# A change to a kernel

A Trainium2 kernel in raw Bass for eight cores. Each change is traced through the code before it is run; then its result is given, and at the end why.

## The reference

~~~python
import math
import jax, jax.numpy as jnp
from jax import lax
import numpy as np
D_MODEL = 1024
BATCH = 4
SEQ = 4096
DEPTH = 2
D_MIX = D_MODEL
N_MIXERS = 4
D_GROUP = D_MIX // N_MIXERS
HEADS_PER_MIXER = 4
HEAD_DIM = D_GROUP // HEADS_PER_MIXER
CHUNK = 128
CONF_KERNEL = 31
POOL_WINDOWS = (2, 4, 8, 16)
SHORT_KERNEL = 3
N_EXPERTS = 16
N_EXPERT_GROUPS = 4
EXPERTS_PER_GROUP = N_EXPERTS // N_EXPERT_GROUPS
TOP_K = 2
D_EXPERT = 512
D_IN_GMLP = 2 * D_GROUP
D_IN_CONF = 2 * D_GROUP
D_IN_POOL = D_GROUP
D_IN_SCONV = 3 * D_GROUP
D_IN = D_IN_GMLP + D_IN_CONF + D_IN_POOL + D_IN_SCONV
ALPHA = (2 * DEPTH) ** 0.25
BETA = (8 * DEPTH) ** -0.25
LN_EPS = 1e-5
RMS_EPS = 1e-6
kernel_name = "hybrid_gmlp_conformer_pool_shortconv_sharedrouter_moe"
def layer_norm(x, g, b):
    xf = x.astype(jnp.float32)
    mu = jnp.mean(xf, -1, keepdims=True)
    var = jnp.mean(jnp.square(xf - mu), -1, keepdims=True)
    y = (xf - mu) * lax.rsqrt(var + LN_EPS)
    return (y * g.astype(jnp.float32) + b.astype(jnp.float32)).astype(x.dtype)
def group_rms_norm(y, g):
    B_, S_, _ = y.shape
    yf = y.astype(jnp.float32).reshape(B_, S_, N_MIXERS, D_GROUP)
    yf = yf * lax.rsqrt(jnp.mean(jnp.square(yf), -1, keepdims=True) + RMS_EPS)
    return (yf.reshape(B_, S_, D_MIX) * g.astype(jnp.float32)).astype(y.dtype)
def causal_depthwise_conv(x, w):
    K, C = w.shape
    return lax.conv_general_dilated(
        x, w[:, None, :].astype(x.dtype), window_strides=(1,),
        padding=[(K - 1, 0)], dimension_numbers=('NWC', 'WIO', 'NWC'),
        feature_group_count=C)
def spatial_gating_mixer(z, ln_g, ln_b, w_s, b_s):
    u, v = jnp.split(z, 2, axis=-1)
    v = layer_norm(v, ln_g, ln_b)
    B_, S_, _ = v.shape
    v = v.reshape(B_, S_ // CHUNK, CHUNK, HEADS_PER_MIXER, HEAD_DIM)
    mask = jnp.tril(jnp.ones((CHUNK, CHUNK), dtype=bool))
    w = jnp.where(mask, w_s, 0).astype(v.dtype)
    s = jnp.einsum('hts,bnshd->bnthd', w, v) + b_s.T[:, :, None].astype(v.dtype)
    return u * s.reshape(B_, S_, D_GROUP)
def conformer_conv_mixer(z, dw_w, dw_b, ln_g, ln_b, pw):
    a, g = jnp.split(z, 2, axis=-1)
    h = a * jax.nn.sigmoid(g)
    h = causal_depthwise_conv(h, dw_w) + dw_b.astype(h.dtype)
    h = jax.nn.silu(layer_norm(h, ln_g, ln_b))
    return h @ pw
def multiscale_pool_mixer(z, w_grp, scale):
    B_, S_, _ = z.shape
    G = len(POOL_WINDOWS)
    zg = z.astype(jnp.float32).reshape(B_, S_, G, HEAD_DIM)
    csum = jnp.pad(jnp.cumsum(zg, axis=1), ((0, 0), (1, 0), (0, 0), (0, 0)))
    windows = jnp.array(POOL_WINDOWS, dtype=jnp.int32)
    t = jnp.arange(S_, dtype=jnp.int32)[:, None]
    lo_idx = jnp.maximum(t + 1 - windows, 0)
    window_sum = csum[:, 1:] - csum[:, lo_idx, jnp.arange(G)]
    count = jnp.minimum(t + 1, windows).astype(jnp.float32)
    pooled = (window_sum / count[None, :, :, None] - zg).astype(z.dtype)
    y = jnp.einsum('bsgd,gde->bsge', pooled, w_grp).reshape(B_, S_, D_GROUP)
    return y * scale
def short_gated_conv_mixer(z, conv_w):
    b_gate, c_gate, h = jnp.split(z, 3, axis=-1)
    return b_gate * causal_depthwise_conv(c_gate * h, conv_w)
def hybrid_mixer(x, w_in, gm_ln_g, gm_ln_b, gm_w_s, gm_b_s, cf_dw_w, cf_dw_b,
                 cf_ln_g, cf_ln_b, cf_pw, pool_w, pool_scale, sc_w, mix_norm_g, w_o):
    z = x @ w_in
    o1 = D_IN_GMLP
    o2 = o1 + D_IN_CONF
    o3 = o2 + D_IN_POOL
    z_a, z_b, z_c, z_d = z[..., :o1], z[..., o1:o2], z[..., o2:o3], z[..., o3:]
    y = jnp.concatenate([
        spatial_gating_mixer(z_a, gm_ln_g, gm_ln_b, gm_w_s, gm_b_s),
        conformer_conv_mixer(z_b, cf_dw_w, cf_dw_b, cf_ln_g, cf_ln_b, cf_pw),
        multiscale_pool_mixer(z_c, pool_w, pool_scale),
        short_gated_conv_mixer(z_d, sc_w),
    ], axis=-1)
    return group_rms_norm(y, mix_norm_g) @ w_o
def grouped_moe(x, router_w, router_b, w_gate, w_up, w_down):
    B_, S_, D = x.shape
    xt = x.reshape(-1, D)
    logits = (xt @ router_w).astype(jnp.float32)
    sel = logits + router_b.astype(jnp.float32)
    grp = sel.reshape(-1, N_EXPERT_GROUPS, EXPERTS_PER_GROUP)
    grp_score = lax.top_k(grp, TOP_K)[0].sum(-1)
    best = jnp.argmax(grp_score, axis=-1)
    in_group = (jnp.arange(N_EXPERTS) // EXPERTS_PER_GROUP)[None, :] == best[:, None]
    masked = jnp.where(in_group, sel, -jnp.inf)
    _, idx = lax.top_k(masked, TOP_K)
    gates = jax.nn.softmax(jnp.take_along_axis(logits, idx, axis=-1), axis=-1)
    dense_gates = (jax.nn.one_hot(idx, N_EXPERTS, dtype=jnp.float32) * gates[..., None]).sum(1)
    y = jnp.zeros(xt.shape, jnp.float32)
    for e in range(N_EXPERTS):
        h = jax.nn.silu(xt @ w_gate[e]) * (xt @ w_up[e])
        y = y + dense_gates[:, e:e + 1] * (h @ w_down[e]).astype(jnp.float32)
    return y.astype(x.dtype).reshape(B_, S_, D)
def setup_inputs(seed: int = 0) -> dict:
    key = jax.random.key(seed)
    ks = jax.random.split(key, 24)
    L = DEPTH
    def nrm(k, shape, scale):
        return jax.random.normal(k, shape, jnp.float32) * scale
    return {
        "x": nrm(ks[0], (BATCH, SEQ, D_MODEL), 1.0),
        "w_in": nrm(ks[1], (L, D_MODEL, D_IN), D_MODEL ** -0.5),
        "gm_ln_g": 1.0 + nrm(ks[2], (L, D_GROUP), 0.02),
        "gm_ln_b": nrm(ks[3], (L, D_GROUP), 0.02),
        "gm_w_s": nrm(ks[4], (L, HEADS_PER_MIXER, CHUNK, CHUNK), CHUNK ** -0.5),
        "gm_b_s": 1.0 + nrm(ks[5], (L, HEADS_PER_MIXER, CHUNK), 0.02),
        "cf_dw_w": nrm(ks[6], (L, CONF_KERNEL, D_GROUP), CONF_KERNEL ** -0.5),
        "cf_dw_b": nrm(ks[7], (L, D_GROUP), 0.02),
        "cf_ln_g": 1.0 + nrm(ks[8], (L, D_GROUP), 0.02),
        "cf_ln_b": nrm(ks[9], (L, D_GROUP), 0.02),
        "cf_pw": nrm(ks[10], (L, D_GROUP, D_GROUP), D_GROUP ** -0.5),
        "pool_w": nrm(ks[11], (L, len(POOL_WINDOWS), HEAD_DIM, HEAD_DIM), HEAD_DIM ** -0.5),
        "pool_scale": 1.0 + nrm(ks[12], (L, D_GROUP), 0.02),
        "sc_w": nrm(ks[13], (L, SHORT_KERNEL, D_GROUP), SHORT_KERNEL ** -0.5),
        "mix_norm_g": 1.0 + nrm(ks[14], (L, D_MIX), 0.02),
        "w_o": nrm(ks[15], (L, D_MIX, D_MODEL), BETA * D_MIX ** -0.5),
        "ln1_g": 1.0 + nrm(ks[16], (L, D_MODEL), 0.02),
        "ln1_b": nrm(ks[17], (L, D_MODEL), 0.02),
        "router_w": nrm(ks[18], (D_MODEL, N_EXPERTS), D_MODEL ** -0.5),
        "router_b": nrm(ks[19], (N_EXPERTS,), 0.01),
        "exp_w_gate": nrm(ks[20], (L, N_EXPERTS, D_MODEL, D_EXPERT), D_MODEL ** -0.5),
        "exp_w_up": nrm(ks[21], (L, N_EXPERTS, D_MODEL, D_EXPERT), D_MODEL ** -0.5),
        "exp_w_down": nrm(ks[22], (L, N_EXPERTS, D_EXPERT, D_MODEL), BETA * D_EXPERT ** -0.5),
        "ln2_g": 1.0 + nrm(ks[23], (L, D_MODEL), 0.02),
        "ln2_b": nrm(jax.random.fold_in(ks[23], 1), (L, D_MODEL), 0.02),
    }
def reference(x, w_in, gm_ln_g, gm_ln_b, gm_w_s, gm_b_s, cf_dw_w, cf_dw_b, cf_ln_g,
              cf_ln_b, cf_pw, pool_w, pool_scale, sc_w, mix_norm_g, w_o, ln1_g, ln1_b,
              router_w, router_b, exp_w_gate, exp_w_up, exp_w_down, ln2_g, ln2_b):
    for l in range(DEPTH):
        m = hybrid_mixer(x, w_in[l], gm_ln_g[l], gm_ln_b[l], gm_w_s[l], gm_b_s[l],
                         cf_dw_w[l], cf_dw_b[l], cf_ln_g[l], cf_ln_b[l], cf_pw[l],
                         pool_w[l], pool_scale[l], sc_w[l], mix_norm_g[l], w_o[l])
        x = layer_norm(ALPHA * x + m, ln1_g[l], ln1_b[l])
        f = grouped_moe(x, router_w, router_b, exp_w_gate[l], exp_w_up[l], exp_w_down[l])
        x = layer_norm(ALPHA * x + f, ln2_g[l], ln2_b[l])
    return x
~~~

## The kernel

This version passes the check below. Parts that the changes do not touch are left out, as marked.

~~~python
from contextlib import ExitStack
import numpy as np
import concourse.bass as bass
import concourse.mybir as mybir
from concourse.bass_utils import run_bass_kernel_spmd
F32 = mybir.dt.float32
BF16 = mybir.dt.bfloat16
I32 = mybir.dt.int32
ALU = mybir.AluOpType
AF = mybir.ActivationFunctionType
AX = mybir.AxisListType
_DSZ = {F32: 4, BF16: 2, I32: 4}
L = 2
D = 1024
NCORES = 8
SEQ = 4096
TM = 2048
HALO = 128
T = TM + HALO
NT = T // 128
NE = 16
DE = 512
ALPHA = float((2 * L) ** 0.25)
LN_EPS = 1e-5
RMS_EPS = 1e-6
NB = 512
XNB = 512
XBLOCKS = [(0, 128)] + [(128 + i * XNB, XNB) for i in range(TM // XNB)]
MBLOCKS = [(0, 128)] + [(128 + i * NB, NB) for i in range(TM // NB)]
XOFF = []
_o = 0
for (_t0, _nb) in XBLOCKS:
    XOFF.append(_o)
    _o += 8 * _nb
XT_COLS = _o
# ... lines 36 to 41 stand in the diff
PP_CLG = 64
PP_CLB = 66
PP_PSC = 68
PP_SCW = 70
PP_MG = 76
# ... lines 47 to 88 left out
class Dram:
    def __init__(self, ap, name):
        self.ap = ap
        self.name = name
        self.entries = {}
    def rows(self, a, c):
        return Ref(self.ap, self, (0, 1, a, c))
# ... lines 96 to 100 left out
LAT = {"pe": 0.2, "act": 0.06, "dve": 0.06, "pool": 0.1, "sp": 0.05}
# ... lines 102 to 106 left out
def _cost(E, w, r):
    n = max(_free(x) for x in list(w) + list(r)) if E.name != "pe" else _free(w[0])
# ... lines 109 to 116 left out
def _bytes(w, r):
    rf = (list(r) + list(w))[0] if not w else w[0]
    n = 128
    for x in (list(w) + list(r)):
        if isinstance(x.buf, Dram):
            continue
        n = 128 * (x.box[3] - x.box[2])
        if x.ap.dtype == BF16:
            n *= 2
        break
    return n
class Op:
    __slots__ = ("E", "fn", "w", "r", "dma", "cost", "lat", "preds", "succs", "npred", "prio", "ready", "fin", "tab")
    def __init__(self, E, fn, w, r, dma, cost, lat, tab=None):
        self.E, self.fn, self.w, self.r, self.dma, self.cost, self.lat, self.tab = E, fn, w, r, dma, cost, lat, tab
def _link(ops):
# ... lines 133 to 136 left out
    for n, op in enumerate(ops):
        if op.dma is not None:
            members.setdefault(op.dma[0], []).append(n)
            if op.dma[2] == 0:
                for k in members.pop(op.dma[0]):
                    last[k] = n
    for n, op in enumerate(ops):
# ... lines 144 to 152 left out
        if op.dma is not None:
            key = op.dma[0]
# ... lines 155 to 157 left out
        for wf in op.w:
            lst = state.setdefault(id(wf.buf), [])
            lst[:] = [e for e in lst if not _cov(wf.box, e[0])]
            lst.append((wf.box, n, True))
        for rf in op.r:
            state.setdefault(id(rf.buf), []).append((rf.box, n, False))
        for k in list(pre):
            if pre[k] and k in last and k < last[k] < n:
                pre[last[k]] = 1
        op.preds = pre
def arrange(ops, hop=0.12, dma_gbs=270.0):
    _link(ops)
    N = len(ops)
    for op in ops:
        op.succs = []
    for n, op in enumerate(ops):
        for k in op.preds:
            ops[k].succs.append(n)
        op.npred = len(op.preds)
        op.ready = 0.0
    for n in range(N - 1, -1, -1):
        op = ops[n]
        best = 0.0
        for s in op.succs:
            if ops[s].prio > best:
                best = ops[s].prio
        op.prio = best + op.cost + op.lat + hop
# ... lines 185 to 187 left out
    for n, op in enumerate(ops):
        free.setdefault(op.E.name, 0.0)
        pool.setdefault(op.E.name, [])
        if op.npred == 0:
            pool[op.E.name].append(n)
# ... lines 193 to 197 left out
    while done < N:
        bt, be = None, None
        for e in free:
            if not pool[e]:
                continue
            if e not in first:
                first[e] = min(ops[n].ready for n in pool[e])
# ... lines 205 to 209 left out
        for k in pool[e]:
            o = ops[k]
# ... lines 212 to 219 left out
        op = ops[n]
# ... lines 221 to 226 left out
        if op.dma is not None:
            b = op.dma[1]
# ... lines 229 to 234 left out
        order.append(n)
        done += 1
        for s in op.succs:
            o = ops[s]
            kind = o.preds[n]
# ... lines 240 to 259 left out
class Emitter:
    def __init__(self, nc, sems):
# ... lines 262 to 267 left out
        self.sp = Eng("sp", nc.sync)
# ... lines 269 to 271 left out
        self.rec = None
        self.prog = None
        self.spans = []
        self.plan = []
    def flush(self):
        ops, self.prog = self.prog, None
        order, starts, span = arrange(ops)
        self.spans.append(span)
        self.plan.append([(ops[n], starts[n]) for n in order])
        for n in order:
            o = ops[n]
            if o.dma is not None:
                self._dma(o.E, o.fn, o.dma[0], o.w, o.r, o.dma[2])
# ... lines 285 to 319 left out
    def replay(self, rec):
        rec()
    def op(self, E, fn, w=(), r=(), tab=None):
        if self.rec is not None:
            self.rec.append(lambda: self.op(E, fn, w, r, tab))
            return None
        if self.prog is not None:
            self.prog.append(Op(E, fn, tuple(w), tuple(r), None, _cost(E, w, r), LAT[E.name], tab))
            return None
        self._waits(E, self._collect(E, r, w, False))
        ins = fn(E.e)
        E.ticket += 1
        ins.then_inc(self.sems[E.sem], 1)
        self._record(r, w, E.sem, E.ticket)
        self.n_inst += 1
        return ins
    def dma(self, E, out, in_, semkey, w=(), r=(), group_left=0):
        self._dma(E, lambda e: e.dma_start(out=out, in_=in_), semkey, w, r, group_left)
    def scatter(self, out, idx, in_, semkey, w=(), r=(), group_left=0):
        self._dma(self.pool, lambda e: e.indirect_dma_start(
            out=out, out_offset=bass.IndirectOffsetOnAxis(ap=idx, axis=0), in_=in_, in_offset=None),
            semkey, w, r, group_left)
    def gather(self, out, in_, idx, semkey, w=(), r=(), group_left=0):
        self._dma(self.pool, lambda e: e.indirect_dma_start(
            out=out, out_offset=None, in_=in_, in_offset=bass.IndirectOffsetOnAxis(ap=idx, axis=0)),
            semkey, w, r, group_left)
    def branch_in(self, tag, bufs):
        engs = [self.pe, self.act, self.dve, self.pool, self.sp]
        saved = [(E.sem, E.ticket, dict(E.seen)) for E in engs], [(b, dict(b.entries)) for b in bufs]
        for E in engs:
# ... lines 350 to 352 left out
    def branch_out(self, tag, saved, dkeys):
        engs = [self.pe, self.act, self.dve, self.pool, self.sp]
        for E in engs:
            for X in engs:
                if X.ticket and E.seen.get(X.sem, 0) < X.ticket:
                    E.e.wait_ge(self.sems[X.sem], X.ticket)
            for k in dkeys:
                if self.dma_count.get(k, 0) and E.seen.get(k, 0) < self.dma_count[k]:
                    E.e.wait_ge(self.sems[k], self.dma_count[k])
        for E, (sk, tk, seen) in zip(engs, saved[0]):
            E.sem, E.ticket, E.seen = sk, tk, seen
        for b, ent in saved[1]:
            b.entries = ent
    def _dma(self, E, start, semkey, w, r, group_left):
        if self.rec is not None:
            self.rec.append(lambda: self._dma(E, start, semkey, w, r, group_left))
            return None
        if self.prog is not None:
            self.prog.append(Op(E, start, tuple(w), tuple(r), (semkey, _bytes(w, r), group_left),
                                1.0 if E.name == "pool" else 0.1, 2.0))
            return None
        self._waits(E, self._collect(E, r, w, True))
        ins = start(E.e)
        c = self.dma_count.get(semkey, 0) + 16
        self.dma_count[semkey] = c
        ins.then_inc(self.sems[semkey], 16)
        self._record(r, w, semkey, c + 16 * group_left)
        self.n_inst += 1
        return ins
def build(n_layers=L, stop=None):
    nc = bass.Bass("TRN2", target_bir_lowering=False, dynamic_dma_scratch_size=8192)
    def din(name, shape):
        return nc.dram_tensor(name, list(shape), F32, kind="ExternalInput").ap()
    x_d = din("x", [T, D])
    ident_d = din("ident", [128, 128])
    maskT_d = din("maskT", [128, 128])
    rcfix_d = din("rcfix", [128, 32])
    invw_d = din("invw", [128, 2])
    hflag_d = din("hflag", [128, 1])
    vmask_d = din("vmask", [128, 1])
    rbb_d = din("rbb", [128, NE])
    ebase_d = din("ebase", [128, NE])
    trash_d = din("trash", [128, 2 * NT])
    pp_d = din("pp", [L, 128, NPP])
    bc3_d = din("bc3", [L, 128, 768])
    lnp_d = din("lnp", [L, 128, 4096])
    gmwT_d = din("gmwT", [L, 128, 512])
    pbd_d = din("pbd", [L, 256, 128])
    w_in_d = din("w_in", [L, D, 2048])
    w_o_d = din("w_o", [L, D, D])
    cf_pw_d = din("cf_pw", [L, 256, 256])
    rw_d = din("router_w", [D, NE])
    wg_d = din("exp_w_gate", [L, NE, D, DE])
    wu_d = din("exp_w_up", [L, NE, D, DE])
    wd_d = din("exp_w_down", [L, NE, DE, D])
    out_d = nc.dram_tensor("out", [TM, D], F32, kind="ExternalOutput").ap()
    xgD = Dram(nc.dram_tensor("xg", [NSLOT + 2 * T, D], BF16, kind="Internal").ap(), "xg")
    ygD = [Dram(nc.dram_tensor("yg%d" % l, [NSLOT, D], F32, kind="Internal").ap(), "yg%d" % l) for l in range(L)]
    with ExitStack() as st:
        allbufs = [xgD] + ygD
        def sb(name, F, dt=F32, P=128):
            h = st.enter_context(nc.sbuf_tensor("s_" + name, [P, F], dt))
            bf = Buf(h, name, P, F, dt)
            allbufs.append(bf)
            return bf
        def ps(name, F, dt=F32):
            h = st.enter_context(nc.psum_tensor(name, [128, F], dt))
            bf = Buf(h, name, 128, F, dt)
# ... lines 421 to 427 stand in the diff
        for l in range(L):
            semnames += [k + "_f%d" % l for k in ("pe", "act", "dve", "pool", "sp",
                                                  "dwg0", "dwu0", "dwd0", "dwg1", "dwu1", "dwd1")]
        sems = {k: st.enter_context(nc.semaphore(k)) for k in semnames}
        em = Emitter(nc, sems)
        em.prog = []
        PE, ACT, DVE, POOL, SP = em.pe, em.act, em.dve, em.pool, em.sp
        xtok = sb("xtok", NT * D)
        xT = sb("xT", XT_COLS, BF16)
        wbuf = sb("wbuf", 24576, BF16)
# ... lines 438 to 448 left out
        rbb = sb("rbb", NE)
# ... lines 450 to 452 left out
        rwb = sb("rwb", 8 * NE, BF16)
# ... lines 454 to 459 left out
        scrb = sb("scrb", 5632, BF16)
# ... lines 461 to 466 left out
        xbs = [(lambda a=0, c=D, k=k: scrb(1536 + k * D + a, 1536 + k * D + c)) for k in range(4)]
        rb = sb("rb", 10 * 64)
        gov = sb("gov", NT * NE)
        geff = sb("geff", 2 * NT)
        gai = sb("gai", 2 * NT, I32)
        sci = sb("sci", 2 * NT, I32)
        trash = sb("trash", 2 * NT)
        ebase = sb("ebase", NE)
# ... lines 475 to 478 left out
        xgS = [(lambda a, c, k=k: xT(k * CT * D + a, k * CT * D + c)) for k in range(2)]
        xgT = [(lambda a, c, k=k: xT((2 + k) * CT * D + a, (2 + k) * CT * D + c)) for k in range(2)]
        ybs = [View(xT, 4 * CT * D + k * 2 * D, F32, D) for k in range(2)] + [View(yT, k * 2 * D, F32, D) for k in range(2)]
        ygs = [(lambda a=0, c=D, k=k: scr(k * D + a, k * D + c)) for k in range(4)] + ybs[2:]
# ... lines 483 to 503 left out
        def ts(E, out, a, s1, op0, s2=None, op1=None):
# ... lines 505 to 527 left out
        def xloc(t0):
            if t0 < 128:
                return 0, t0
            return 1 + (t0 - 128) // XNB, (t0 - 128) % XNB
        def xT_tok(t0, n, kc):
            xb_, c0 = xloc(t0)
            nbx = XBLOCKS[xb_][1]
            assert c0 + n <= nbx
            return xT(XOFF[xb_] + kc * nbx + c0, XOFF[xb_] + kc * nbx + c0 + n)
        def xtile(i, f0=0, f1=D):
            return xtok(i * D + f0, i * D + f1)
        def pipeline(items, stages):
            n, m = len(items), len(stages)
            for step in range(n + m - 1):
                for k in range(m - 1, -1, -1):
                    idx = step - k
                    if 0 <= idx < n:
                        stages[k](idx, items[idx])
        def SMT(i, a, c):
            return sm(i * 17 + a, i * 17 + c)
        def ln_stages(goff, ring0=0):
            def sA(r, i):
                for c in range(2):
                    em.op(DVE, lambda e, c=c: e.bn_stats(out=SMT(i, c * 6, c * 6 + 6).ap, in_=xtile(i, c * 512, (c + 1) * 512).ap),
                          w=[SMT(i, c * 6, c * 6 + 6)], r=[xtile(i, c * 512, (c + 1) * 512)])
# ... lines 553 to 558 left out
            def sC(r, i):
                act(xtile(i), xtile(i), AF.Identity, bias=SMT(i, 16, 17), scale=SMT(i, 15, 16))
            def sD(r, i):
                tt(POOL, xtile(i), xtile(i), lnp(goff, goff + D), ALU.mult)
                tt(POOL, xtile(i), xtile(i), lnp(goff + D, goff + 2 * D), ALU.add)
            return [sA, sB, sC, sD]
        def xT_stages(scale0=None, alpha_after=False, pt_fixed=None):
            def sE(r, i):
                xb = xbs[r % 4]
                if scale0 is not None and i == 0:
                    act(xb(), xtile(i), AF.Identity, scale=scale0)
                elif alpha_after:
                    act(xb(), xtile(i), AF.Identity, scale=1.0 / ALPHA)
                else:
                    cpy(ACT, xb(), xtile(i))
            def sF(r, i):
                xb = xbs[r % 4]
                pT = pTs[r % 2 if pt_fixed is None else pt_fixed]
                for kc in range(8):
                    em.op(PE, lambda e, kc=kc: e.transpose(out=pT(kc * 128, (kc + 1) * 128).ap, in_=xb(kc * 128, (kc + 1) * 128).ap,
                                                    identity=identb().ap),
                          w=[pT(kc * 128, (kc + 1) * 128)], r=[xb(kc * 128, (kc + 1) * 128), identb()])
            def sG(r, i):
                pT = pTs[r % 2 if pt_fixed is None else pt_fixed]
                b, c0 = xloc(i * 128)
                nb = XBLOCKS[b][1]
                dst = xT(XOFF[b], XOFF[b] + 8 * nb).v(
                    lambda ap: ap.rearrange("p (k t) -> p k t", k=8)[:, :, c0:c0 + 128])
                src = pT().v(lambda ap: ap.rearrange("p (k t) -> p k t", k=8))
                cpy(ACT, dst, src)
            return [sE, sF, sG]
        def rms_group(yf, nb, gcol, c0):
            sq = S(TM0 + 2, 0, nb)
            for j in range(2):
                act(sq, yf[j], AF.Square)
                mm(B[4](0, nb), ones(), sq, j == 0, j == 1)
            ve = S(TM0 + 1, 0, nb)
            ts(DVE, ve, B[4](0, nb), 1.0 / 256.0, ALU.mult, RMS_EPS, ALU.add)
# ... lines 597 to 608 stand in the diff
        em.op(DVE, lambda e: e.memset(ones().ap, 1.0), w=[ones()])
# ... lines 610 to 623 stand in the diff
                       w=[wbuf(16384 + q * 4096, 16384 + (q + 1) * 4096)], group_left=1 - q)
        def load_layer_params(l):
            lst = [(SP, ppb(), pp_d[l]), (SP, bc3(), bc3_d[l]), (SP, lnp(), lnp_d[l, :, 0:2048]), (SP, wmS(), gmwT_d[l])]
            n = len(lst)
            for k, (E, rf, d) in enumerate(lst):
                em.dma(E, rf.ap, d, "dpar", w=[rf], group_left=n - 1 - k)
            em.dma(POOL, pwb().ap.rearrange("p (k n) -> p k n", k=2),
                   cf_pw_d[l].rearrange("(k p) n -> p k n", p=128), "dparp", w=[pwb()], group_left=1)
            em.dma(POOL, pbd().ap.rearrange("p (k n) -> p k n", k=2),
                   pbd_d[l].rearrange("(k p) n -> p k n", p=128), "dparp", w=[pbd()], group_left=0)
            ts(DVE, lnp(), lnp(), ALPHA, ALU.mult)
            tt(DVE, wmT().v(lambda ap: ap.rearrange("p (h t) -> p h t", h=4)),
               wmS().v(lambda ap: ap.rearrange("p (h t) -> p h t", h=4)),
               maskT().v(lambda ap: ap.rearrange("p (o t) -> p o t", o=1).to_broadcast([128, 4, 128])), ALU.mult)
        def load_expert(l, e, tag=""):
            s = e % 2
            base = s * 12288
            em.dma(POOL, wbuf(base, base + 4096).ap.rearrange("p (k n) -> p k n", k=8),
                   wg_d[l, e].rearrange("(k p) n -> p k n", p=128), "dwg%d%s" % (s, tag), w=[wbuf(base, base + 4096)])
            em.dma(POOL, wbuf(base + 4096, base + 8192).ap.rearrange("p (k n) -> p k n", k=8),
                   wu_d[l, e].rearrange("(k p) n -> p k n", p=128), "dwu%d%s" % (s, tag), w=[wbuf(base + 4096, base + 8192)])
            em.dma(POOL, wbuf(base + 8192, base + 12288).ap.rearrange("p (k n) -> p k n", k=4),
# ... lines 646 to 654 stand in the diff
        dgi = [0]
        pre_e0 = [False]
        def zbank():
            b = B[2 + zrot[0] % 2]
            zrot[0] += 1
            return b
        def zmm(bank, t0, nb, col0):
            for kc in range(8):
                mm(bank(0, nb), win(kc, col0, col0 + 128), xT_tok(t0, nb, kc), kc == 0, kc == 7)
        def finish_dump():
            for i in range(1, NT):
                em.dma(SP, out_d[(i - 1) * 128:i * 128, :], xtile(i).ap, "dout", r=[xtile(i)])
            SP.e.wait_ge(sems["dout"], em.dma_count["dout"])
# ... lines 668 to 671 left out
        for l in range(n_layers):
# ... lines 673 to 677 left out
            def G_section(b):
                t0, nb = MBLOCKS[b]
                tiles = list(range(t0 // 128, (t0 + nb) // 128))
                state_only = last and b == 0 and stop is None
                GS = 292
                def g_bufs(r):
# ... lines 684 to 689 left out
                    vb = lambda a, c: scrb(1024 + a, 1024 + c)
                    return pUV, pS_, sl, u_sb, vn, yg, q, vb, pTs[1]
                def g0(r, i):
                    pUV = g_bufs(r)[0]
                    for kc in range(8):
                        mm(pUV(), xT_tok(i * 128, 128, kc), win(kc, 0, 512), kc == 0, kc == 7)
# ... lines 696 to 736 left out
                def g9(r, i):
                    pT = g_bufs(r)[8]
                    c0 = i * 128 - t0
# ... lines 740 to 744 left out
            def CPS_section(b):
                t0, nb = MBLOCKS[b]
# ... lines 747 to 884 left out
            def O0_section(b):
                t0, nb = MBLOCKS[b]
                tiles = list(range(t0 // 128, (t0 + nb) // 128))
                for r, i in enumerate(tiles):
                    c0 = i * 128 - t0
# ... lines 890 to 896 left out
            def A_section(b):
                t0, nb = MBLOCKS[b]
                tiles = list(range(t0 // 128, (t0 + nb) // 128))
                pipeline(tiles, ln_stages(0) + xT_stages(alpha_after=True, pt_fixed=0))
            def R_section(b):
                t0, nb = MBLOCKS[b]
# ... lines 903 to 954 left out
                for t in range(nt):
                    if t == 0:
                        cpy(DVE, ac(0, NE), cum)
                    else:
                        tt(DVE, ac(t * NE, (t + 1) * NE), ac((t - 1) * NE, t * NE), mka((t - 1) * NE, t * NE), ALU.add)
                tt(DVE, cum, ac(n - NE, n), mka(n - NE, n), ALU.add)
# ... lines 961 to 989 left out
                tt(DVE, gov(i0 * NE, (i0 + nt) * NE), eq1, eq2, ALU.add)
                for t in range(nt):
                    for k in range(2):
                        c = k * NT + i0 + t
                        m = c
                        em.scatter(xgD.ap, sci(c, c + 1).ap, xbs[t]().ap, "dsc", w=[xgD.rows(m, m + 1)],
                                   r=[xbs[t](), sci(c, c + 1)], group_left=2 * nt - 1 - (2 * t + k))
                if b == len(MBLOCKS) - 1:
                    mm(col(128, NE), onesb(), cum, True, True)
                    rmax(m1.v(lambda ap: ap[:, 0:1]), col(128, NE), NE)
                    ts(DVE, flag(), m1.v(lambda ap: ap[:, 0:1]), float(CAP), ALU.is_gt)
            def recorded(fn, *a):
                em.rec = []
                fn(*a)
                r_, em.rec = em.rec, None
                return r_
            def interleave(ra, rb):
                na, nb_ = len(ra), len(rb)
                out, ia, ib = [], 0, 0
                while ia < na or ib < nb_:
                    if ib >= nb_ or (ia < na and ia * nb_ <= ib * na):
                        out.append(ra[ia]); ia += 1
                    else:
                        out.append(rb[ib]); ib += 1
                return out
            nblk = len(MBLOCKS)
            skip0 = last and stop is None
            if skip0:
                CPS_section(0)
            fb = 1 if skip0 else 0
            G_section(fb)
            CPS_section(fb)
            O0_section(fb)
# ... lines 1023 to 1028 stand in the diff
                        em.replay(rec)
                    O0_section(b + 1)
                    pass
                else:
                    for rec in ra:
                        em.replay(rec)
# ... lines 1035 to 1037 left out
            em.dma(SP, lnp().ap, lnp_d[l, :, 2048:4096], "dln2", w=[lnp()])
            load_expert(l, 0)
            load_expert(l, 1)
            yg = ygD[l]
            def x_load(e):
                s = e % 2
                em.dma(SP, xgS[s](0, CT * D).ap.rearrange("p (j d) -> p j d", j=CT),
                       xgD.ap[e * CAP:(e + 1) * CAP, :].rearrange("(j p) d -> p j d", p=128), "dxg%d" % s,
                       w=[xgS[s](0, CT * D)], r=[xgD.rows(0, 1000)])
            def x_turn(e, j):
                s = e % 2
                pT = pTs[j % 2]
                for kc in range(8):
                    src = xgS[s](j * D + kc * 128, j * D + (kc + 1) * 128)
                    dst = pT(kc * 128, (kc + 1) * 128)
                    em.op(PE, lambda e_, src=src, dst=dst: e_.transpose(out=dst.ap, in_=src.ap, identity=identb().ap),
                          w=[dst], r=[src, identb()])
                dst = xgT[s](0, CT * D).v(
# ... lines 1056 to 1062 left out
            for e_ in range(NE):
                s = e_ % 2
                base = s * 12288
                hb0 = s * 4 * CAP
                for fc in range(4):
                    pG = B[(fc % 2) * 2]
                    pU = B[(fc % 2) * 2 + 1]
                    for (pX, w0) in ((pG, base), (pU, base + 4096)):
                        for kc in range(8):
                            mm(pX(0, CAP), wbuf(w0 + kc * 512 + fc * 128, w0 + kc * 512 + (fc + 1) * 128),
                               xgT[s](kc * CAP, (kc + 1) * CAP), kc == 0, kc == 7)
                    sg = SG(fc % 2, CAP)
                    act(sg, pG(0, CAP), AF.Silu)
                    tt(DVE, scrb(hb0 + fc * CAP, hb0 + (fc + 1) * CAP), sg, pU(0, CAP), ALU.mult)
                    if e_ + 1 < NE and fc >= 1:
                        x_turn(e_ + 1, fc - 1)
                if e_ + 2 < NE:
                    x_load(e_ + 2)
                for j in range(CT):
                    yb = ybs[yi % 4]
                    for nh in range(2):
                        pY = B[4 + nh]
                        for fc in range(4):
                            mm(pY(), scrb(hb0 + fc * CAP + j * 128, hb0 + fc * CAP + (j + 1) * 128),
                               wbuf(base + 8192 + fc * 1024 + nh * 512, base + 8192 + fc * 1024 + (nh + 1) * 512),
                               fc == 0, fc == 3)
                        cpy(DVE, yb(nh * 512, (nh + 1) * 512), pY())
                    r0 = e_ * CAP + j * 128
                    em.dma(SP, yg.ap[r0:r0 + 128, :], yb().ap, "dy%d" % (yi % 4), w=[yg.rows(r0, r0 + 128)], r=[yb()])
                    yi += 1
                if e_ + 2 < NE:
                    load_expert(l, e_ + 2)
            em.flush()
            for E in (PE, ACT, DVE, POOL, SP):
# ... lines 1097 to 1100 left out
            with nc.If(over != 0):
                saved = em.branch_in(tag, allbufs)
                tl = list(range(1 if last else 0, NT))
                pipeline(tl, xT_stages(alpha_after=True))
# ... lines 1105 to 1107 left out
                for e_ in range(NE):
                    base = (e_ % 2) * 12288
                    for b, (t0, nb) in enumerate(XBLOCKS):
# ... lines 1111 to 1113 left out
                        for fc in range(4):
                            pG = B[(fc % 2) * 2]
                            pU = B[(fc % 2) * 2 + 1]
                            for (pX, w0) in ((pG, base), (pU, base + 4096)):
                                for kc in range(8):
                                    mm(pX(0, nb), wbuf(w0 + kc * 512 + fc * 128, w0 + kc * 512 + (fc + 1) * 128),
                                       xT_tok(t0, nb, kc), kc == 0, kc == 7)
                            sg = SG(fc % 2, nb)
                            act(sg, pG(0, nb), AF.Silu)
                            tt(DVE, scrb(hb0 + fc * nb, hb0 + (fc + 1) * nb), sg, pU(0, nb), ALU.mult)
                        for i in range(t0 // 128, (t0 + nb) // 128):
                            c0 = i * 128 - t0
                            for nh in range(2):
                                pY = B[4 + nh]
                                for fc in range(4):
                                    mm(pY(), scrb(hb0 + fc * nb + c0, hb0 + fc * nb + c0 + 128),
                                       wbuf(base + 8192 + fc * 1024 + nh * 512, base + 8192 + fc * 1024 + (nh + 1) * 512),
                                       fc == 0, fc == 3)
                                stt(DVE, xtile(i, nh * 512, (nh + 1) * 512), pY(), gov(i * NE + e_, i * NE + e_ + 1),
                                    xtile(i, nh * 512, (nh + 1) * 512), ALU.mult, ALU.add)
                        it += 1
                    if e_ + 2 < NE:
                        load_expert(l, e_ + 2, tag)
                em.branch_out(tag, saved, ["dw%s%d%s" % (k, s_, tag) for k in "gud" for s_ in range(2)])
            nc.end_ifs()
            em.prog = []
            if not last:
                load_layer_weights(l + 1)
            def c_gather(r, i):
                for k in range(2):
                    q = (r % 3) * 2 + k
                    c = k * NT + i
                    em.gather(ygs[q]().ap, yg.ap, gai(c, c + 1).ap, "dg%d" % q, w=[ygs[q]()],
                              r=[yg.rows(0, NSLOT), gai(c, c + 1)])
            def c_add(r, i):
                for k in range(2):
                    q = (r % 3) * 2 + k
                    c = k * NT + i
                    stt(DVE, xtile(i), ygs[q](), geff(c, c + 1), xtile(i), ALU.mult, ALU.add)
            def c_out(r, i):
                em.dma(SP, out_d[(i - 1) * 128:i * 128, :], xtile(i).ap, "dout", r=[xtile(i)])
            def c_scale(r, i):
                tt(POOL, xtile(i), xtile(i), lnp(0, D), ALU.mult)
                tt(DVE, xtile(i), xtile(i), lnp(D, 2 * D), ALU.add)
            stages = [c_gather, lambda r, i: None, c_add] + ln_stages(0)[:3] + [c_scale]
            if last:
                pipeline(list(range(1, NT)), stages + [c_out])
            else:
                pipeline(list(range(NT)), stages + xT_stages(scale0=hflag()))
                load_layer_params(l + 1)
        em.flush()
        SP.e.wait_ge(sems["dout"], em.dma_count["dout"])
        build.stats = (em.n_inst, em.n_wait)
        build.em = em
    return nc
_CACHE = {}
def _host_consts(half):
    ident = np.eye(128, dtype=np.float32)
    s = np.arange(128)
    maskT = (s[:, None] <= s[None, :]).astype(np.float32)
    wins = np.array([2, 4, 8, 16])
    p = np.arange(128)
    rcfix = np.zeros((128, 32), np.float32)
    invw = np.zeros((128, 2), np.float32)
    for j in range(2):
        w = wins[2 * j + (p // 64)].astype(np.float32)
        invw[:, j] = 1.0 / w
        t = np.arange(16, dtype=np.float32)[None, :]
        if half == 0:
            rcfix[:, j * 16:(j + 1) * 16] = 1.0 / np.minimum(t + 1.0, w[:, None])
        else:
            rcfix[:, j * 16:(j + 1) * 16] = 1.0 / w[:, None]
    hflag = np.full((128, 1), float(half), np.float32)
    vmask = hflag * (p[:, None] >= HALO - 32).astype(np.float32)
    return ident, maskT, rcfix, invw, hflag, vmask
def kernel(x, w_in, gm_ln_g, gm_ln_b, gm_w_s, gm_b_s, cf_dw_w, cf_dw_b, cf_ln_g, cf_ln_b, cf_pw, pool_w,
           pool_scale, sc_w, mix_norm_g, w_o, ln1_g, ln1_b, router_w, router_b, exp_w_gate, exp_w_up,
           exp_w_down, ln2_g, ln2_b):
    f = lambda a: np.ascontiguousarray(np.asarray(a, dtype=np.float32))
    x = f(x)
    pp = np.zeros((L, 128, NPP), np.float32)
    bc3 = np.zeros((L, 128, 768), np.float32)
    lnp = np.zeros((L, 128, 4096), np.float32)
    gmwT = np.zeros((L, 128, 512), np.float32)
    pbd = np.zeros((L, 256, 128), np.float32)
# ... lines 1199 to 1201 left out
    for l in range(L):
# ... lines 1203 to 1221 left out
            gmwT[l, :, h * 128:(h + 1) * 128] = gm_w_s[l, h].T
        for g in range(4):
            c, q = g // 2, g % 2
            pbd[l, c * 128 + q * 64:c * 128 + (q + 1) * 64, q * 64:(q + 1) * 64] = pool_w[l, g]
    ebase = np.zeros((128, NE), np.float32) + (np.arange(NE) * CAP)[None, :].astype(np.float32)
    trash = np.zeros((128, 2 * NT), np.float32) + NSLOT
    trash += (np.arange(2)[:, None] * T + np.arange(NT)[None, :] * 128).reshape(1, 2 * NT) + np.arange(128)[:, None]
    rbb = np.ascontiguousarray(np.broadcast_to(f(router_b)[None, :], (128, NE))).astype(np.float32)
    shared = {
        "pp": pp, "bc3": bc3, "lnp": lnp, "gmwT": gmwT, "pbd": pbd, "rbb": rbb, "ebase": ebase, "trash": trash,
        "w_in": f(w_in), "w_o": f(w_o), "cf_pw": f(cf_pw), "router_w": f(router_w),
        "exp_w_gate": f(exp_w_gate), "exp_w_up": f(exp_w_up), "exp_w_down": f(exp_w_down),
    }
    in_maps = []
    for c in range(NCORES):
        bi, half = c // 2, c % 2
        xc = np.zeros((T, D), np.float32)
        xc[HALO:] = x[bi, half * TM:(half + 1) * TM]
        if half == 1:
            xc[:HALO] = x[bi, TM - HALO:TM]
# ... lines 1242 to 1244 left out
        in_maps.append(m)
    if "nc" not in _CACHE:
        _CACHE["nc"] = build()
    res = run_bass_kernel_spmd(_CACHE["nc"], in_maps, core_ids=list(range(NCORES)))
    out = np.zeros((4, SEQ, D), np.float32)
# ... lines 1250 to 1253 left out
~~~

## The check

Each version is built for the chip and then run in the instruction-level simulator with its race detector on. The run must end, and the outputs must be finite and agree with the reference within bounds. A version can fail by a data race, a semaphore race, a deadlock, NaN or inf, wrong values, a read of memory that it has not written, or a refusal by the build. The simulator fills memory that was never written with NaN and refuses most reads of bytes that still belong to an earlier tile. The race detector takes semaphore waits and drains, with what follows from them, as order. Queue order serves between TensorE's matmuls and transposes, except in the row-tile case below; on another engine it does not order a compute instruction's write after an earlier compute instruction's read, whatever the distance. It also counts as data races, when nothing orders them, two engines on one PSUM bank and 32-partition quadrant, reads included; two matmuls from different row tiles of one tiling mode into one bank and quadrant; and two Pool instructions in which different Q7 cores both read or both write the same 16 partitions, the cores being counted from each operand's start partition. A wait on an engine's compute instruction covers its earlier compute instructions. Most reads of SBUF or PSUM bytes last written under another tensor's name are refused, padding included.

## Change 1, to the kernel above

~~~diff
--- before.py
+++ after.py
@@ -36,6 +36,7 @@
 CAP = 384
 CT = CAP // 128
 NSLOT = NE * CAP
+WING = [(0, 512), (512, 1024), (1024, 1280), (1280, 2048)]
 NPP = 86
 PP_DW = 0
 PP_DWB = 62
@@ -421,7 +422,8 @@
             bf.whole = True
             allbufs.append(bf)
             return bf
-        semnames = ["pe", "act", "dve", "pool", "sp", "dx", "dc", "dpar", "dwin", "dwo",
+        semnames = ["pe", "act", "dve", "pool", "sp", "dx0", "dx1", "dx2", "dx3", "dx4", "dc", "dpar",
+                    "dwin0", "dwin1", "dwin2", "dwin3", "dwo",
                     "dwg0", "dwu0", "dwd0", "dwg1", "dwu1", "dwd1", "dout", "dln2", "dcp", "dparp",
                     "dz", "dsc", "dxg0", "dxg1", "dy0", "dy1", "dy2", "dy3",
                     "dg0", "dg1", "dg2", "dg3", "dg4", "dg5"]
@@ -597,12 +599,17 @@
             powm(ve, ve, nb)
             for j in range(2):
                 stt(DVE, yT((c0 + j) * nb, (c0 + j + 1) * nb), yf[j], ppb(gcol + j, gcol + j + 1), ve, ALU.mult, ALU.mult)
-        for i in range(NT):
-            em.dma(SP, xtile(i).ap, x_d[i * 128:(i + 1) * 128, :], "dx", w=[xtile(i)], group_left=NT - 1 - i)
         cl = [(identf, ident_d), (maskT, maskT_d), (rcfix, rcfix_d), (invw, invw_d), (hflag, hflag_d), (vmask, vmask_d), (rbb, rbb_d),
               (ebase, ebase_d), (trash, trash_d)]
         for n, (bf, d) in enumerate(cl):
             em.dma(SP, bf().ap, d, "dc", w=[bf()], group_left=len(cl) - 1 - n)
+        def x_in(b, after=()):
+            t0, nb = MBLOCKS[b]
+            for i in range(t0 // 128, (t0 + nb) // 128):
+                em.dma(SP, xtile(i).ap, x_d[i * 128:(i + 1) * 128, :], "dx%d" % b, w=[xtile(i)], r=after,
+                       group_left=(t0 + nb) // 128 - 1 - i)
+        x_in(0)
+        x_in(1)
         em.dma(POOL, rwb().ap.rearrange("p (k n) -> p k n", k=8), rw_d.rearrange("(k p) n -> p k n", p=128), "dcp",
                w=[rwb()])
         cpy(ACT, identb(), identf())
@@ -610,14 +617,11 @@
         em.op(DVE, lambda e: e.memset(onesb().ap, 1.0), w=[onesb()])
         tt(DVE, trib(), maskT(), identf(), ALU.subtract)
         em.op(DVE, lambda e: e.memset(scrb(0, D).ap, 0.0), w=[scrb(0, D)])
-        em.dma(SP, xgD.ap[0:NSLOT, :].rearrange("(j p) d -> p j d", p=128),
-               scrb(0, D).ap.rearrange("p (o d) -> p o d", o=1).to_broadcast([128, NSLOT // 128, D]), "dz",
-               w=[xgD.rows(0, 1000)], r=[scrb(0, D)])
         def load_layer_weights(l):
-            for q in range(4):
-                em.dma(POOL, wbuf(q * 4096, (q + 1) * 4096).ap.rearrange("p (k n) -> p k n", k=2),
-                       w_in_d[l, q * 256:(q + 1) * 256, :].rearrange("(k p) n -> p k n", p=128), "dwin",
-                       w=[wbuf(q * 4096, (q + 1) * 4096)], group_left=3 - q)
+            for q, (c0, c1) in enumerate(WING):
+                em.dma(POOL, wbuf(c0 * 8, c1 * 8).ap.rearrange("p (k n) -> p k n", k=8),
+                       w_in_d[l, :, c0:c1].rearrange("(k p) n -> p k n", p=128), "dwin%d" % q,
+                       w=[wbuf(c0 * 8, c1 * 8)])
             for q in range(2):
                 em.dma(POOL, wbuf(16384 + q * 4096, 16384 + (q + 1) * 4096).ap.rearrange("p (k n) -> p k n", k=4),
                        w_o_d[l, q * 512:(q + 1) * 512, :].rearrange("(k p) n -> p k n", p=128), "dwo",
@@ -646,9 +650,21 @@
                    wd_d[l, e].rearrange("(k p) n -> p k n", p=128), "dwd%d%s" % (s, tag), w=[wbuf(base + 8192, base + 12288)])
         load_layer_weights(0)
         load_layer_params(0)
-        pipeline(list(range(NT)), xT_stages())
+        def X_section(b):
+            t0, nb = MBLOCKS[b]
+            pipeline(list(range(t0 // 128, (t0 + nb) // 128)), xT_stages(pt_fixed=1))
+        for b_ in range(2, len(MBLOCKS)):
+            x_in(b_, [wbuf(16384, 24576)])
+        em.dma(SP, xgD.ap[0:NSLOT, :].rearrange("(j p) d -> p j d", p=128),
+               scrb(0, D).ap.rearrange("p (o d) -> p o d", o=1).to_broadcast([128, NSLOT // 128, D]), "dz",
+               w=[xgD.rows(0, 1000)], r=[scrb(0, D), xtile(NT - 1)])
+        X_section(0)
+        X_section(1)
         def win(kc, c0, c1):
-            return wbuf(kc * 2048 + c0, kc * 2048 + c1)
+            for (g0_, g1_) in WING:
+                if g0_ <= c0 and c1 <= g1_:
+                    o = g0_ * 8 + kc * (g1_ - g0_) - g0_
+                    return wbuf(o + c0, o + c1)
         def wo(kc, c0, c1):
             return wbuf(16384 + kc * 1024 + c0, 16384 + kc * 1024 + c1)
         zrot = [0]
@@ -1023,6 +1039,8 @@
             em.op(DVE, lambda e: e.memset(mka(128, 144).ap, 0.0), w=[mka(128, 144)])
             for b in range(fb, nblk):
                 ra = recorded(A_section, b) + recorded(R_section, b)
+                if l == 0 and b + 2 < nblk:
+                    ra = interleave(ra, recorded(X_section, b + 2))
                 if b + 1 < nblk:
                     x = interleave(ra, recorded(G_section, b + 1))
                     for rec in interleave(x, recorded(CPS_section, b + 1)):
~~~

### Trace

1. Hunks in order.
 - `WING` splits the 2048 `w_in` columns at 512, 1024 and 1280.
 - Semaphores: `dx` becomes `dx0..dx4`, and `dwin` becomes `dwin0..dwin3`.
 - The single x load becomes `x_in(b)`. Blocks 0 and 1 load at once.
 - The zero fill of `xgD` (`dz`) moves later and also reads `xtile(NT - 1)`. `wbuf` now holds w_in column group by column group.
 - `X_section(b)` replaces the global x transpose, using `xT_stages(pt_fixed=1)` (`xbs`, `pTs[1]`, `xT`). Blocks 2..4 load after `wbuf(16384, 24576)`. `win()` gets new indices.
 - In the layer 0 loop, `recorded(X_section, b + 2)` is interleaved with A and R of block b.

2. Semaphore count. The base list has 5 engine names, 5 dx, `dc`, `dpar`, 4 dwin, `dwo`, 6 expert, 4 (`dout` to `dparp`), 8 (`dz` to `dy3`) and 6 dg, which is 41. The loop adds 2 x 11 = 22, giving 63 of the 256 on the core, of which some are reserved. Closed.

3. Do the `dx` groups close? Block 0 has i=0 and `group_left` 1-1-0=0, total 16. Block 1 has i=1..4 and `group_left` 4-i = 3,2,1,0, total 64. Block 4 has i=13..16 and 17-1-i = 3..0, total 64. Every record is `c + 16 * group_left`, so readers wait for 16 or 64, the full total, never an intermediate count. The Trainium skill's DMA page says only the full count means landed; this holds.

4. Does `wbuf` match `win`? Group 0 fills 0..4096, group 1 4096..8192, group 2 8192..10240 and group 3 10240..16384, ending where `wo` begins. For column 1280 and kc=7, `o` = 10240 + 7*768 - 1280 = 14336, so the start is 15616, which is 10240 + 7*768. For kc=0, column 512, the start is 4096 - 512 + 512 = 4096. `win(kc, 0, 512)` fits group 0. `zmm` takes 128 columns; the boundaries are multiples of 128, so a 128-aligned `col0` fits one group. The `col0` values in CPS are left out. The loads remain casts on POOL, the SWDGE form the cast needs.

5. Does the second use of `dwinq` race? `load_layer_weights(1)` overwrites bytes that expert loads wrote and PE read, so it is behind those PE tickets. Group 3's box 10240..16384 is only partly covered by expert 0's 8192..12288 and expert 1's 12288..16384. A surviving entry asks only for `dwin3` >= 16, which earlier readers already required. The layer 1 load comes after the branch. No two increments are loose against it.

6. The `after` read of `wbuf(16384, 24576)` makes SP wait for both `dwo` DMAs. These POOL loads depend on no x tile, so no cycle appears. `dz` then waits for tile 16. It reads `scrb(0, D)`, written by the memset, and `xbs` begins at `scrb` 1536, so the early X sections do not touch its source. The scatters into `xgD` still conflict with its `w` box and wait.

7. Is every `xT` block written before its use? X(0) and X(1) come before the loop. Iteration b=0 runs G(1), CPS(1) and X(2). Iteration b=1 runs G(2) and X(3). Iteration b=2 runs G(3) and X(4), and b=3 runs G(4). With `nblk`=5 the last X is emitted at b=2. This ordering holds, and no unwritten block is read.

8. Which scratch do the interleaved streams share? `A_section` uses `xT_stages(alpha_after=True, pt_fixed=0)` and `X_section` uses `xT_stages(pt_fixed=1)`. Both run `xb = xbs[r % 4]`, and r restarts at 0 in each pipeline. The PSUM buffers differ, but the four SBUF tiles at `scrb` 1536..5632 are identical. `R_section` also scatters `xbs[t]().ap` at its end, so A's contents must survive until R finishes. Could the positions keep the two lifetimes apart?

9. Run b=1, with X(3) of 4 tiles. X records 40 ops: E0 at 0, F0 at 1..8, E1 at 9, G0 at 10, F1 at 11..18, E2 at 19, G1 at 20, F2 at 21..28, E3 at 29, G2 at 30, F3 at 31..38, G3 at 39. `interleave` emits X item ib once ia/na > ib/40. X therefore writes `xbs[3]` near 72.5% of A+R and reads it from 77.5% to 95%.

10. A writes `xbs[3]` in its own E3, followed by 8 F3 transposes and G3, then all of R, whose printed tail alone has 4+1+1 ops and 8 scatters. The last two scatters read `xbs[3]`. To stay clean, X's reads up to 95% of A+R would all have to precede A's E3. At least 23 ops follow A's E3, and it stands within the first roughly 80 ops, so 95% of the list cannot come before it: with na = 90 the mark is 85 while E3 is at most 67, and a larger R moves the mark further past E3. Lines 903 to 954 are left out, yet no count of them helps.

11. Consequences for tile 3. If X E3 comes after A E3, which any sizeable R gives, the scatter sends raw x of tile 12 instead of the layer-normed tile 4 divided by ALPHA. If it comes before, A E3 overwrites it before X's F3 has finished, and `xT` of block 3 gets wrong columns. Tile 0 shows the same: X E0 comes after the first A op, and X E2 at 47.5% lands well before the scatters. The iteration b=2 with X(4) repeats it.

12. Would this be a race instead? `_link` and `_collect` see the `scrb` boxes in replayed order and add WAR, WAW and RAW waits. The clobber is thus an ordered overwrite: the detector has an order for it, and the data are wrong. `arrange` moves ops only under those dependencies and cannot restore the lost contents.

13. Is `pTs[1]` also shared? `g_bufs` returns `pTs[1]` and g9 takes it as `pT`, while X(b+2) writes it and copies it in `sG`. Recorded G(b+1) is interleaved with the list holding X, so either side's transpose can be overwritten before its copy. The exact G columns are in left-out lines. This is again ordered by the emitter and finite.

14. Weighing. Loads, groups, weight layout and block order hold. The certain fault is the shared `xbs` ring between A/R and X within one interleaved program. The overwritten data are finite activations from written buffers, so NaN and unwritten reads are not expected. Expert inputs for whole 128-token tiles are replaced by unrelated tokens, far outside any rounding bound. The forecast is wrong values.

Verdict before the run: it gives wrong values (chance of passing: 3 in 100).

### Result

The version gave wrong values.

~~~text
output 0 (4, 4096, 1024): relative error 3.396e-01 (under 2e-2 is asked for); farthest at (0, 1771, 510): 2.7675588130950928 for -0.08166712522506714
~~~

## Trying a fix

Steps 8 to 12 found it: X(b+2) and A/R interleave on one `xbs` ring, which fits finite output with relative error 3.396e-01. Emitting X whole ahead of the interleaved streams also separates its `pTs[1]` use from G's (step 13); separate `xbs` alone would leave that.

~~~diff
--- before.py
+++ after.py
@@ -1041,5 +1041,5 @@
                 ra = recorded(A_section, b) + recorded(R_section, b)
                 if l == 0 and b + 2 < nblk:
-                    ra = interleave(ra, recorded(X_section, b + 2))
+                    X_section(b + 2)
                 if b + 1 < nblk:
                     x = interleave(ra, recorded(G_section, b + 1))
~~~

`recorded` has already cleared `em.rec`, so X(b+2) enters `em.prog` complete before A, R, G and CPS; each later reuse of `xbs` or `pTs[1]` follows its last X read. Block b+2 is still transposed before G(b+2). No space or semaphore is added, and `arrange` may still overlap independent ops. The remaining risk is scratch in left-out lines that stays live at the loop's start, or a second fault in the new loads; both look small. Chance of passing: 88 in 100.

The patched version passed the check.

The run confirms that emitting `X_section(b + 2)` whole ahead of the others cures the fault; the patched version was not run on a chip. It gives up the interleaved emission, so A's staging in `xbs` and G's use of `pTs[1]` wait for X's last reads. The cause's "separate `xbs` alone would leave that" was not tested, and G's columns are left out. With `build(n_layers=1)`, `fb` is likely 1 and X(2) is then never emitted; that needs mending too.

## Why change 1 failed

The emitter decides the rule: it orders overlapping accesses in replay order and does not know how long contents must live. An interleave of two recorded streams therefore keeps data right only if neither stream writes the same bytes of a buffer between the other's write and last read of them.

The original kernel emitted every x transpose before the loop, so no X lifetime on `xbs` or `pTs[1]` met those of A, R and G. The emitted order of the failing version is itself wrong, so a chip would compute wrong values too (not run).

The trace in hindsight. The forecast was right. Steps 8 to 11 decided it, and the interleave positions recount correctly.

Step 11 does not support its claim "Tile 0 shows the same": X's E0 is emitted second, before A's E0, and X's E2 writes `xbs[2]`, so no clash on `xbs[0]` is shown.

Step 10 counts 23 following ops but omits A's G2; the printed lines give 24, and "at least" survives. Its "roughly 80 ops" rests on left-out lines.

Step 13 named a second overlap whose columns are left out. The patched version removes it together with the one on `xbs`. The results fit step 12, ordered and finite overwrites, but do not show how much each overlap contributed.

To carry over. When recorded sections are interleaved under an emitter that orders accesses automatically, list every scratch ring and PSUM buffer each section uses, and check that no lifetime from write to last read spans the other section's write to the same bytes.
